# A change to a kernel

A Trainium2 kernel in raw Bass. Each change is traced through the code before it is run; then its result is given, and at the end why.

## The inputs

From the reference program:

~~~python
D_MODEL = 1024
BATCH = 1
SEQ = 1024
DEPTH = 1
GLA_HEADS = 4
GLA_DK = D_MODEL // 2
GLA_DV = D_MODEL
GLA_HEAD_DK = GLA_DK // GLA_HEADS
GLA_HEAD_DV = GLA_DV // GLA_HEADS
GLA_RANK = 16
GLA_TAU = 16.0
GLA_CHUNK = 64
LRU_WIDTH = D_MODEL
LRU_BLOCKS = 8
LRU_BLOCK_W = LRU_WIDTH // LRU_BLOCKS
CONV_WIDTH = 4
LRU_C = 8.0
PEER_HEADS = 8
PEER_NKEYS = 128
PEER_EXPERTS = PEER_NKEYS * PEER_NKEYS
PEER_DKEY = 256
PEER_HALF = PEER_DKEY // 2
PEER_TOPK = 16
PEER_TOKEN_BLOCK = 128
EPS = 1e-6
SPLIT_SIZES = (GLA_DK, GLA_DK, GLA_DV, GLA_DV, GLA_RANK, LRU_WIDTH, LRU_WIDTH, D_MODEL, D_MODEL)
D_IN = 2 * GLA_DK + 2 * GLA_DV + GLA_RANK + 2 * LRU_WIDTH + 2 * D_MODEL
kernel_name = 'hybrid_gla_rglru_peer_block'
_drawn_inputs = setup_inputs
def setup_inputs(seed: int = 0) -> dict:
    key = jax.random.key(seed)
    ks = jax.random.split(key, 26)
    D = D_MODEL
    nrm = jax.random.normal
    def gain(k, n):
        return 1.0 + 0.05 * nrm(k, (DEPTH, n), jnp.float32)
    lam_u = jax.random.uniform(ks[17], (DEPTH, LRU_WIDTH), jnp.float32, minval=0.9, maxval=0.999)
    lam_p = lam_u ** (1.0 / LRU_C)
    return {
        'x': nrm(ks[0], (BATCH, SEQ, D), jnp.float32),
        'c': nrm(ks[1], (BATCH, D), jnp.float32),
        'w_ada': 0.5 * D ** -0.5 * nrm(ks[2], (DEPTH, D, 6 * D), jnp.float32),
        'b_ada': 0.02 * nrm(ks[3], (DEPTH, 6 * D), jnp.float32),
        'norm_pre_mix': gain(ks[4], D),
        'norm_post_mix': gain(ks[5], D),
        'w_in': D ** -0.5 * nrm(ks[6], (DEPTH, D, D_IN), jnp.float32),
        'w_alpha': GLA_RANK ** -0.5 * nrm(ks[7], (DEPTH, GLA_RANK, GLA_DK), jnp.float32),
        'b_alpha': 0.1 * nrm(ks[8], (DEPTH, GLA_DK), jnp.float32),
        'gla_norm': gain(ks[9], GLA_DV),
        'conv_w': CONV_WIDTH ** -0.5 * nrm(ks[10], (DEPTH, CONV_WIDTH, LRU_WIDTH), jnp.float32),
        'conv_b': 0.02 * nrm(ks[11], (DEPTH, LRU_WIDTH), jnp.float32),
        'lru_w_a': LRU_BLOCK_W ** -0.5 * nrm(ks[12], (DEPTH, LRU_BLOCKS, LRU_BLOCK_W, LRU_BLOCK_W), jnp.float32),
        'lru_b_a': 0.02 * nrm(ks[13], (DEPTH, LRU_BLOCKS, LRU_BLOCK_W), jnp.float32),
        'lru_w_x': LRU_BLOCK_W ** -0.5 * nrm(ks[14], (DEPTH, LRU_BLOCKS, LRU_BLOCK_W, LRU_BLOCK_W), jnp.float32),
        'lru_b_x': 0.02 * nrm(ks[15], (DEPTH, LRU_BLOCKS, LRU_BLOCK_W), jnp.float32),
        'lru_lambda': jnp.log(lam_p) - jnp.log1p(-lam_p),
        'w_out': D ** -0.5 * nrm(ks[16], (DEPTH, D, D), jnp.float32),
        'norm_pre_ffn': gain(ks[18], D),
        'norm_post_ffn': gain(ks[19], D),
        'peer_w_query': D ** -0.5 * nrm(ks[20], (DEPTH, D, PEER_HEADS * PEER_DKEY), jnp.float32),
        'peer_sub_keys': PEER_HALF ** -0.5 * nrm(ks[21], (DEPTH, PEER_HEADS, 2, PEER_NKEYS, PEER_HALF), jnp.float32),
        'peer_u': D ** -0.5 * nrm(ks[22], (DEPTH, PEER_EXPERTS, D), jnp.float32),
        'peer_v': D ** -0.5 * nrm(ks[23], (DEPTH, PEER_EXPERTS, D), jnp.float32),
    }
def setup_inputs(seed=0):
    import zlib
    import numpy as np
    out = dict(_drawn_inputs(seed))
    spreads = {}
    factors = {'lru_b_a': 6.464, 'lru_b_x': 4.186, 'norm_post_ffn': 3.994}
    for name, (base, spread) in spreads.items():
        noise = np.random.default_rng([zlib.crc32(name.encode()), seed]).standard_normal(out[name].shape)
        drawn = base * np.exp(spread * noise) if base else spread * noise
        out[name] = jnp.asarray(drawn.astype(out[name].dtype))
    for name, factor in factors.items():
        out[name] = (out[name] * factor).astype(out[name].dtype)
    return out
~~~

## The kernel

This version passes the check below. Parts that the changes do not touch are left out, as marked.

~~~python
from contextlib import ExitStack
import concourse.bass as bass
from concourse import mybir
F32 = mybir.dt.float32
F32R = mybir.dt.float32r
U32 = mybir.dt.uint32
ALU = mybir.AluOpType
ACT = mybir.ActivationFunctionType
AX = mybir.AxisListType
P = 128
D = 1024
T = 1024
KC = D // P
TC = T // P
HALF = 512
EPS = 1e-6
HEADS, DK, DV, RANK = 4, 128, 256, 16
# ... lines 18 to 23 left out
PH, NK, TOPK = 8, 128, 16
# ... lines 25 to 27 left out
    def __init__(self, eng, sem, base=0):
        self.eng, self.sem, self.base, self.n, self.outer = eng, sem, base, 0, []
# ... lines 30 to 44 left out
def conditioning_and_lru(nc, ctx, keep, a, mod_dram, merged_dram):
    hh, hl, ident = keep["hh"], keep["hl"], keep["ident"]
    Q = 256
    CQ = Q // P
    MOD1 = 2 * D // Q
    with ExitStack() as scope:
        def sb(name, shape, dt=F32):
            return scope.enter_context(nc.sbuf_tensor(name, shape, dt))
        def sem(name):
            return ctx.enter_context(nc.semaphore(name))
# ... lines 55 to 59 left out
        mod = sb("mod_tile", [P, 2, Q])
# ... lines 61 to 63 left out
        cols = sb("cols1", [P, 2 * KC])
# ... lines 65 to 73 left out
        raw = arena[:, 0:KC * T].rearrange("p (k t) -> p k t", k=KC)
# ... lines 75 to 78 left out
        small_in, consts = sem("small_in"), sem("consts1")
# ... lines 80 to 89 left out
        cols_ready, h_out, hi_out, lo_out = sem("cols_ready"), sem("h_out"), sem("hi_out"), sem("lo_out")
# ... lines 91 to 103 left out
        def _(sp):
            def load_ada(m, s):
                sp.dma_start(ada[:, s], a["w_ada"][bass.ds(m, 1)].rearrange("o p k c -> p (o k) c")).then_inc(ada_in[s], 16)
                sp.dma_start(ada_bias[:, s], a["b_ada"][bass.ds(m, 1), :].broadcast_to([P, Q])).then_inc(ada_in[s], 16)
            sp.dma_start(cT[:], a["cT"]).then_inc(small_in, 16)
            sp.dma_start(gain[:], a["gain1"]).then_inc(small_in, 16)
            sp.dma_start(par[:], a["lru_par"]).then_inc(small_in, 16)
            sp.dma_start(ident[:], a["ident"]).then_inc(small_in, 16)
            for s in range(2):
                load_ada(s, s)
            with sp.Fori(1, MOD1 // 2) as g:
# ... lines 115 to 121 left out
            with sp.Fori(0, KC) as j:
# ... lines 123 to 126 left out
                for i in range(3):
                    sp.wait_ge(w_split, 3 * j + i + 1)
                    sp.dma_start(wt[:, i], a["w_lru"][bass.ds(j + 1, 1), i].rearrange("o p k c -> p (o k) c")).then_inc(w_in[i], 16)
                sp.wait_ge(p_gi, j + 1)
                sp.dma_start(wgate[:], a["lru_w"][bass.ds(j + 1, 1)].rearrange("o p g c -> p (o g) c")).then_inc(wg_in, 16)
# ... lines 132 to 135 left out
        def _(pool):
# ... lines 137 to 141 left out
            with pool.Fori(1, TC // 2) as q:
                for s in range(2):
                    pool.wait_ge(x_scaled, 2 * q + s - 1)
                    pool.sem_inc(pool_go, 1)
                    pool.dma_start(xt[:, s], a["x"][bass.ds(2 * q + s, 1)].rearrange("o p d -> (o p) d")).then_inc(x_in[s], 16)
            def split(i, j):
                pool.wait_ge(w_in[i], 16 * (j + 1))
                pool.wait_ge(projected[i], j)
                pool.sem_inc(pool_go, 1)
                g.tensor_copy(wh[:, i], wt[:, i]).then_inc(w_hi, 1)
                pool.wait_ge(w_hi, 3 * j + i + 1)
# ... lines 153 to 161 stand in the diff
                        for s in range(2):
                            pool.wait_ge(mod_out, MOD1 + 2 * j + s + 1)
                            pool.sem_inc(pool_go, 1)
                            pool.dma_start(mod_dram[:, bass.ds((2 * j + s) * Q, Q)], mod[:, s]).then_inc(mod_stored[s], 16)
# ... lines 166 to 168 left out
                pool.dma_start(merged_dram[:, bass.ds(j, 1), :].rearrange("p o t -> p (o t)"), lru[:]).then_inc(lru_stored, 16)
# ... lines 170 to 173 left out
        def _(act):
            S = nc.scalar
            act.wait_ge(small_in, 64)
            S.activation(cact[:], cT[:], ACT.Tanh, scale=0.5).then_inc(c_tanh, 1)
            act.wait_ge(par_abs, 1)
            S.activation(ptmp[:, 1], ptmp[:, 0], ACT.Exp, scale=-1.0).then_inc(par_exp, 1)
            act.wait_ge(consts, 2)
            def turned(c, s):
                act.wait_ge(x_turned, c + 1)
                S.activation(raw[:, :, bass.ds(c * P, P)], (ps_xl, ps_xg)[s][:].rearrange("p (k t) -> p k t", k=KC), ACT.Copy).then_inc(raw_out, 1)
            with act.Fori(0, TC // 2) as q:
                for s in range(2):
# ... lines 186 to 189 left out
                    S.activation(junk, xt[:, s], ACT.Square, scale=D ** -0.5, accum_out=ss[:, s:s + 1]).then_inc(x_sq, 1)
                    act.wait_ge(x_sq, c + 1)
                    S.activation(ss[:, s:s + 1], ss[:, s:s + 1], ACT.Sqrt, bias=eps[:]).then_inc(x_root, 1)
                    act.wait_ge(x_rstd, c + 1)
                    act.wait_ge(x_turned, c)
                    S.activation(xn, xt[:, s], ACT.Copy, scale=rstd[:, s:s + 1]).then_inc(x_scaled, 1)
                    turned(c, s)
# ... lines 197 to 203 stand in the diff
                act.wait_ge(projected[0], j + 1)
                act.wait_ge(xc_ready, j)
                S.activation(xlp[:, 3:3 + T], ps_xl[:], ACT.Copy).then_inc(xl_out, 1)
                act.wait_ge(projected[1], j + 1)
                act.wait_ge(lru_out, j)
                S.activation(xg, ps_xg[:], ACT.Copy).then_inc(xg_out, 1)
                act.wait_ge(pin_ready, j + 1)
                S.activation(tg, pin, ACT.Tanh, scale=GELU_B).then_inc(tg_out, 1)
                act.wait_ge(projected[2], j + 1)
                S.activation(tb, ps_gb[:], ACT.Tanh, scale=0.5).then_inc(tb_out, 1)
                act.wait_ge(p_gr, j + 1)
                act.wait_ge(parj_ready, j + 1)
                S.activation(tr, ps_gate[:], ACT.Tanh, scale=0.5, bias=parj[:, 5:6]).then_inc(tr_out, 1)
                act.wait_ge(p_gi, j + 1)
                S.activation(ti, ps_xl[:], ACT.Tanh, scale=0.5, bias=parj[:, 6:7]).then_inc(ti_out, 1)
                act.wait_ge(nla_ready, j + 1)
                S.activation(av, tr, ACT.Exp, scale=-1.0).then_inc(a_out, 1)
                S.activation(th, tr, ACT.Tanh).then_inc(th_out, 1)
                act.wait_ge(mu2_ready, j + 1)
                S.activation(mu, mu, ACT.Sqrt).then_inc(mu_root, 1)
        @block.tensor
        def _(pe):
# ... lines 226 to 229 left out
            pe.wait_ge(small_in, 64)
            with pe.Fori(0, TC // 2) as q:
# ... lines 232 to 241 left out
            pe.wait_ge(lo_out, KC)
            def project(ps, i, j, free):
                pe.wait_ge(w_split, 3 * j + i + 1)
                pe.wait_ge(free, j)
                for s in range(T // HALF):
                    cs = slice(s * HALF, (s + 1) * HALF)
# ... lines 248 to 250 left out
            with pe.Fori(0, KC) as j:
# ... lines 252 to 261 left out
                for s in range(T // HALF):
                    last = nc.tensor.matmul(ps_gate[:, s * HALF:(s + 1) * HALF], wgate[:, 0], xc[:, s * HALF:(s + 1) * HALF], start=True, stop=True)
                last.then_inc(p_gr, 1)
                pe.wait_ge(xl_out, j + 1)
                for s in range(T // HALF):
                    last = nc.tensor.matmul(ps_xl[:, s * HALF:(s + 1) * HALF], wgate[:, 1], xc[:, s * HALF:(s + 1) * HALF], start=True, stop=True)
                last.then_inc(p_gi, 1)
        @block.vector
        def _(dve):
# ... lines 271 to 273 left out
            def ada_sums(m, s, count):
# ... lines 275 to 277 left out
                for k in range(1, KC - 1):
                    step(v.scalar_tensor_tensor(ada_sum[:, s], ada[:, s, k], cact[:, k:k + 1], ada_sum[:, s], ALU.mult, ALU.add))
                v.scalar_tensor_tensor(ada_sum[:, s], ada[:, s, KC - 1], cact[:, KC - 1:KC], ada_sum[:, s], ALU.mult, ALU.add).then_inc(ada_ready, 1)
            def mod_tile(m, s):
                dve.wait_ge(ada_done, m + 1)
                v.tensor_tensor(mod[:, s], ada_banks[s], ada_bias[:, s], ALU.add).then_inc(mod_out, 1)
                dve.wait_ge(mod_out, m + 1)
            dve.wait_ge(small_in, 64)
# ... lines 286 to 288 left out
            step(v.tensor_scalar(cact[:], cact[:], 1.0, 0.5, ALU.add, ALU.mult))
            step(v.tensor_tensor(cact[:], cact[:], cT[:], ALU.mult))
            with dve.Fori(0, MOD1 // 2) as q:
                step.loop(q, 2 * (SUMS + 2))
                for s in range(2):
# ... lines 294 to 296 left out
                    v.reciprocal(rstd[:, s:s + 1], ss[:, s:s + 1]).then_inc(x_rstd, 1)
                    mod_tile(m, s)
                    step(v.tensor_tensor(diag.rearrange("p (k c) -> p k c", k=CQ), mod[:, s].rearrange("p (k c) -> p k c", k=CQ),
                                         ident[:].unsqueeze(1).broadcast_to([P, CQ, P]), ALU.mult))
# ... lines 301 to 306 stand in the diff
            step(v.tensor_tensor(ptmp[:, 2], ptmp[:, 1], ptmp[:, 3], ALU.mult))
            step(v.tensor_tensor(ptmp[:, 3], ptmp[:, 2], ptmp[:, 2], ALU.mult))
            step(v.tensor_scalar(ptmp[:, 4], ptmp[:, 3], 1.0 / 17, None, ALU.mult))
            for m in (15, 13, 11, 9, 7, 5, 3):
                step(v.scalar_tensor_tensor(ptmp[:, 4], ptmp[:, 4], 1.0 / m, ptmp[:, 3], ALU.add, ALU.mult))
            step(v.scalar_tensor_tensor(ptmp[:, 4], ptmp[:, 4], 1.0, ptmp[:, 2], ALU.add, ALU.mult))
            step(v.tensor_scalar(ptmp[:, 0], lam, -0.5 * SCAN_C, 0.0, ALU.mult, ALU.max))
# ... lines 314 to 322 stand in the diff
                step.loop(j, 2 * SUMS + 3 + 1 + 4 + 3)
                v.tensor_copy(parj[:], par[:, bass.ds(j * NPAR, NPAR)]).then_inc(parj_ready, 1)
                dve.wait_ge(xl_out, j + 1)
                dve.wait_ge(parj_ready, j + 1)
                step(v.tensor_scalar(xc, xlp[:, 3:3 + T], parj[:, 3:4], parj[:, 4:5], ALU.mult, ALU.add))
                step(v.scalar_tensor_tensor(xc, xlp[:, 2:2 + T], parj[:, 2:3], xc, ALU.mult, ALU.add))
                step(v.scalar_tensor_tensor(xc, xlp[:, 1:1 + T], parj[:, 1:2], xc, ALU.mult, ALU.add))
                v.scalar_tensor_tensor(xc, xlp[:, 0:T], parj[:, 0:1], xc, ALU.mult, ALU.add).then_inc(xc_ready, 1)
# ... lines 331 to 337 left out
                v.scalar_tensor_tensor(pin, pin, 1.0, xg, ALU.add, ALU.mult).then_inc(pin_ready, 1)
                dve.wait_ge(tr_out, j + 1)
                v.tensor_scalar(tr, tr, 1.0, parj[:, 7:8], ALU.add, ALU.mult).then_inc(nla_ready, 1)
# ... lines 341 to 343 left out
                v.scalar_tensor_tensor(mu, mu, 1.0, th, ALU.add, ALU.mult).then_inc(mu2_ready, 1)
                dve.wait_ge(ti_out, j + 1)
                step(v.scalar_tensor_tensor(ti, ti, 1.0, xc, ALU.add, ALU.mult))
                dve.wait_ge(tg_out, j + 1)
                step(v.scalar_tensor_tensor(tg, tg, 1.0, xg, ALU.add, ALU.mult))
                dve.wait_ge(tb_out, j + 1)
                step(v.scalar_tensor_tensor(tg, tb, 1.0, tg, ALU.add, ALU.mult))
                dve.wait_ge(mu_root, j + 1)
                step(v.scalar_tensor_tensor(mu, ti, 0.5, mu, ALU.mult, ALU.mult))
                step(v.tensor_tensor_scan(th, av, mu, 0.0, ALU.mult, ALU.add))
# ... lines 354 to 357 left out
def gated_linear_attention(nc, ctx, keep, a, merged_dram):
    hh, hl, ident = keep["hh"], keep["hl"], keep["ident"]
    TILES = 8
    NL = LEVELS + 1
    with ExitStack() as scope:
        def sb(name, shape, dt=F32):
            return scope.enter_context(nc.sbuf_tensor(name, shape, dt))
        def sem(name):
            return ctx.enter_context(nc.semaphore(name))
        ps_a = scope.enter_context(nc.psum_tensor("ps_a", [P, T], F32))
        ps_b = scope.enter_context(nc.psum_tensor("ps_b", [P, T], F32))
        ps_s = scope.enter_context(nc.psum_tensor("ps_s", [P, NL * P], F32))
# ... lines 370 to 384 left out
        V = sb("V", [P, TC, DV])
# ... lines 386 to 394 left out
        S = sb("S", [P, 2, P])
# ... lines 396 to 403 left out
        small_in, const = sem("small_in2"), sem("consts2")
# ... lines 405 to 409 left out
        z_done, q_done, k_done, v_done = sem("z_done"), sem("q_done"), sem("k_done"), sem("v_done")
# ... lines 411 to 413 left out
        q_out, k_out, v_out = sem("q_out"), sem("k_out"), sem("v_out")
# ... lines 415 to 419 left out
        s_done, s_masked, s_ready = sem("s_done"), sem("s_masked"), sem("s_ready")
        kt_done, kt_out = sem("kt_done"), sem("kt_out")
        o_done, up_done, state_out = sem("o_done"), sem("up_done"), sem("state_out")
# ... lines 423 to 428 left out
        def _(sp):
            sp.dma_start(w_al, a["w_al"]).then_inc(al_in, 16)
            sp.dma_start(masks[:], a["masks"]).then_inc(small_in, 16)
            sp.dma_start(hpar[:], a["head_par"]).then_inc(small_in, 16)
            def load_tile(n, s):
                sp.dma_start(wt[:, s], a["w_head"][bass.ds(n, 1)].rearrange("o p k c -> p (o k) c")).then_inc(wt_in[s], 16)
# ... lines 435 to 440 left out
            def head(h, last):
                for i in range(2, TILES if last else TILES + 2):
                    sp.wait_ge(w_split, TILES * h + i - 1)
                    load_tile(TILES * h + i, i % 2)
                    if i == 3 and not last:
                        sp.wait_ge(z_done, h + 1)
                        sp.dma_start(w_alpha[:], a["w_alpha"][bass.ds(h + 1, 1)].rearrange("o r c -> (o r) c")).then_inc(wal_in, 16)
# ... lines 448 to 456 left out
        def _(pool):
# ... lines 458 to 463 left out
            g.tensor_tensor(w_all[:], w_al, w_alh[:], ALU.subtract).then_inc(al_split, 1)
            def split(h, i):
# ... lines 466 to 470 left out
                g.tensor_tensor(wl[:, i % 4], wt[:, i % 2], wh[:, i % 4], ALU.subtract).then_inc(w_split, 1)
            def gate_tiles(h):
                for i, (used, count) in enumerate(((q_done, 1), (k_done, 1), (v_done, 2), (v_done, 2))):
# ... lines 474 to 477 left out
            with pool.Fori(0, HEADS - 1) as h:
# ... lines 479 to 484 left out
        def _(act):
            act.wait_ge(const, 1)
            act.wait_ge(al_done, 1)
            nc.scalar.activation(alow[:], ps_a[0:RANK, :], ACT.Copy).then_inc(al_out, 1)
            with act.Fori(0, HEADS) as h:
# ... lines 490 to 492 left out
                nc.scalar.activation(zl, ps_a[:], ACT.Abs, bias=hp[:, 0:1]).then_inc(z_abs, 1)
                act.wait_ge(z_abs, 2 * h + 1)
                nc.scalar.activation(zl, zl, ACT.Exp, scale=-1.0).then_inc(z_abs, 1)
                act.wait_ge(z_abs, 2 * h + 2)
                nc.scalar.activation(zl, zl, ACT.Ln, bias=1.0).then_inc(l_out, 1)
                act.wait_ge(q_done, h + 1)
                act.wait_ge(s_done, TC * h)
# ... lines 500 to 509 stand in the diff
                    act.wait_ge(diff_ready, NL * h + n + 1)
                    nc.scalar.activation(pairs[:, :, 0], pairs[:, :, 0], ACT.Exp, scale=-1.0 / TAU)
                    nc.scalar.activation(pairs[:, :, 1], pairs[:, :, 1], ACT.Exp, scale=1.0 / TAU).then_inc(exp_out, 1)
                act.wait_ge(diff_ready, NL * h + NL)
# ... lines 514 to 519 stand in the diff
                    act.wait_ge(rg_done, TC * h + u + 1)
                    if i < 2:
                        nc.scalar.activation(gate[:, i, s * HALF:(s + 1) * HALF], bank, ACT.Copy).then_inc(r_raw, 1)
                    if u >= 2:
                        act.wait_ge(gate_step, TC * h + u - 1)
                    nc.scalar.activation(tnh[:, s], bank, ACT.Tanh, scale=0.5).then_inc(rg_out, 1)
                for i, bank in enumerate((ps_t, ps_o)):
                    act.wait_ge(kt_done, 2 * h + i + 1)
                    nc.scalar.activation(kdT[:, 4 * i:4 * i + 4].rearrange("p c d -> p (c d)"), bank[:], ACT.Copy).then_inc(kt_out, 1)
                def turned_out(c):
                    act.wait_ge(ot_done, TC * h + c + 1)
                    nc.scalar.activation(oT[:, :, c * P:(c + 1) * P], ps_t[:, 0:2 * P].rearrange("p (v t) -> p v t", v=2), ACT.Copy).then_inc(ot_out, 1)
                for c in range(TC):
# ... lines 533 to 536 left out
                    nc.scalar.activation(junk[:], o, ACT.Square, scale=DV ** -0.5, accum_out=ss[:, c:c + 1]).then_inc(o_sq, 1)
                    act.wait_ge(o_sq, n + 1)
                    nc.scalar.activation(ss[:, c:c + 1], ss[:, c:c + 1], ACT.Sqrt, bias=eps[:]).then_inc(o_root, 1)
# ... lines 540 to 542 left out
                    nc.scalar.activation(on[:, c % 2], o, ACT.Copy, scale=rstd[:, c:c + 1]).then_inc(on_out, 1)
# ... lines 544 to 547 left out
        def _(pe):
            def project(out, w_h, w_l, halves=range(T // HALF)):
                for s in halves:
                    cs = slice(s * HALF, (s + 1) * HALF)
                    for kk in range(KC):
                        last = split_product(nc, out[:, cs], w_h[:, kk], w_l[:, kk], hh[:, kk, cs], hl[:, kk, cs], kk == 0, kk == KC - 1)
                return last
            pe.wait_ge(al_split, 1)
            project(ps_a[0:RANK], w_alh, w_all).then_inc(al_done, 1)
            pe.wait_ge(al_out, 1)
            with pe.Fori(0, HEADS) as h:
# ... lines 559 to 566 left out
                project(ps_b, wh[:, 0], wl[:, 0]).then_inc(q_done, 1)
# ... lines 568 to 570 left out
                project(ps_a, wh[:, 1], wl[:, 1]).then_inc(k_done, 1)
                pe.wait_ge(w_split, TILES * h + 4)
                for i, (bank, free) in enumerate(((ps_b, q_out), (ps_a, k_out))):
                    pe.wait_ge(free, h + 1)
                    for c in range(4 * i, 4 * i + 4):
                        ct = slice(c * P, (c + 1) * P)
                        for kk in range(KC):
                            last = split_product(nc, bank[:, (c % 4) * DV:(c % 4 + 1) * DV], hh[:, kk, ct], hl[:, kk, ct], wh[:, 2:4, kk], wl[:, 2:4, kk], kk == 0, kk == KC - 1)
                    last.then_inc(v_done, 1)
                def gate_half(u):
                    pe.wait_ge(w_split, TILES * h + 4 + u // 2 + 1)
                    if u < 2:
                        pe.wait_ge(v_out, 2 * h + 1)
                    else:
                        pe.wait_ge(rg_out, TC * h + u - 1)
                    project(ps_b, wh[:, u // 2], wl[:, u // 2], [u % 2]).then_inc(rg_done, 1)
                def scores(c):
                    cols = slice(c * P, (c + 1) * P)
                    bank = ps_s
                    if c >= 1:
                        pe.wait_ge(s_masked, TC * h + c)
                    if c == 0:
                        pe.wait_ge(x_ready, (LEVELS + 2) * (h + 1))
                    for n in range(LEVELS):
                        nc.tensor.matmul(bank[:, n * P:(n + 1) * P], X[:, n, cols], X[:, n, cols], start=True, stop=True)
                    nc.tensor.matmul(bank[:, LEVELS * P:], k[:, cols], q[:, cols], start=True, stop=True).then_inc(s_done, 1)
# ... lines 597 to 602 left out
                scores(0)
                for i, bank in enumerate((ps_t, ps_o)):
                    for c in range(4):
                        last = nc.tensor.transpose(bank[:, c * P:(c + 1) * P], kd[:, (4 * i + c) * P:(4 * i + c + 1) * P], ident[:])
                    last.then_inc(kt_done, 1)
                gate_half(0)
                for c in range(TC):
                    if c + 1 < TC:
                        scores(c + 1)
                    n = TC * h + c
                    bank = o_banks[c % 2]
                    pe.wait_ge(s_ready, n + 1)
                    if c >= 2:
                        pe.wait_ge(on_out, n - 1)
                    if c == 1:
                        pe.wait_ge(v_out, 2 * h + 2)
                    last = nc.tensor.matmul(bank, S[:, c % 2], V[:, c], start=True, stop=(c == 0))
                    if c == 0:
                        last.then_inc(o_done, 1)
                    else:
                        pe.wait_ge(state_out, n)
                        nc.tensor.matmul(bank, qe[:, c * P:(c + 1) * P], state[:], start=False, stop=True).then_inc(o_done, 1)
                    pe.wait_ge(kt_out, 2 * h + 2)
                    pe.wait_ge(state_out, n)
                    nc.tensor.matmul(ps_o[:, 0:DV], kdT[:, c], V[:, c], start=True, stop=True).then_inc(up_done, 1)
# ... lines 628 to 633 left out
        def _(dve):
            v = nc.vector
            step = Chain(dve, dve_step)
            dve.wait_ge(small_in, 32)
            dve.wait_ge(const, 2)
            with dve.Fori(0, HEADS) as h:
                step.loop(h, 2 + 4)
                v.tensor_copy(hp[:], hpar[:, bass.ds(h * 3, 3)]).then_inc(hp_ready, 1)
# ... lines 642 to 644 left out
                v.tensor_scalar(cum, ps_a[:], hp[:, 0:1], 0.0, ALU.add, ALU.min).then_inc(z_min, 1)
                dve.wait_ge(z_min, h + 1)
                dve.wait_ge(l_out, h + 1)
                step(v.tensor_tensor(zl, cum, zl, ALU.subtract))
                dve.wait_ge(z_min, h + 1)
                for c in range(TC):
                    ct = slice(c * P, (c + 1) * P)
                    last = v.tensor_tensor_scan(cum[:, ct], ones[:], zl[:, ct], 0.0, ALU.mult, ALU.add)
                step(last)
                dve.wait_ge(o_done, TC * h)
                for n in range(LEVELS):
# ... lines 656 to 658 left out
                    middle = c4[:, :, 0:1, half - 1:half].broadcast_to([P, nb, 2, half])
                    v.tensor_tensor(X[:, n].rearrange("p (b w t) -> p b w t", w=2, t=half), c4, middle, ALU.subtract).then_inc(diff_ready, 1)
                c3 = cum.rearrange("p (c t) -> p c t", t=P)
                v.tensor_tensor(kd[:].rearrange("p (c t) -> p c t", t=P), c3, c3[:, :, P - 1:P].broadcast_to([P, TC, P]), ALU.subtract).then_inc(diff_ready, 1)
# ... lines 663 to 673 left out
                def gate_half(u):
# ... lines 675 to 679 left out
                    v.scalar_tensor_tensor(part, tnh[:, u % 2], 1.0, part, ALU.add, ALU.mult).then_inc(gate_step, 1)
                def mask(c):
# ... lines 682 to 688 left out
                    v.tensor_reduce(S[:, c % 2], sm[:].rearrange("p (l t) -> p t l", l=NL), AX.X, ALU.add).then_inc(s_ready, 1)
                mask(0)
                for c in range(TC):
# ... lines 692 to 694 left out
                    dve.wait_ge(up_done, n + 1)
# ... lines 696 to 699 left out
                    else:
                        dve.wait_ge(state_out, n)
                        v.scalar_tensor_tensor(state[:], state[:], elast[:, c:c + 1], up, ALU.mult, ALU.add).then_inc(state_out, 1)
# ... lines 703 to 713 left out
def peer_block(nc, ctx, keep, a, mod_dram, merged_dram, out):
    ident = keep["ident"]
    R = 8
    GROUPS = TOPK // R
    VR = ND = 4
    with ExitStack() as scope:
        def sb(name, shape, dt=F32):
            return scope.enter_context(nc.sbuf_tensor(name, shape, dt))
        def sem(name):
            return ctx.enter_context(nc.semaphore(name))
        def psum(name, cols):
            return scope.enter_context(nc.psum_tensor(name, [P, cols], F32))
        ps_acc, ps_y, ps_h, ps_sc = psum("ps_acc", D), psum("ps_y", D), psum("ps_h", D), psum("ps_sc", HALF)
        Wk = sb("Wk", [P, KC, 2 * PH * NK])
        w_out = sb("w_out", [P, KC, D])
        mod = sb("mod", [P, 4 * D])
        mT = sb("mT", [P, KC, P])
        x2n, x2c = sb("x2n", [P, D]), sb("x2c", [P, D])
        h2n, h2c = sb("h2n", [P, D]), sb("h2c", [P, D])
        h2T = sb("h2T", [P, KC, P])
        yf = sb("yf", [P, D])
        ur, vr = sb("ur", [P, R, D]), sb("vr", [P, VR, D])
# ... lines 736 to 740 left out
        sc2 = sb("sc2", [P, 2, NK])
# ... lines 742 to 754 left out
        dots = sb("dots", [P, R])
        gel = sb("gel", [P, R])
        coef = sb("coef", [P, GROUPS, R])
        eps = sb("eps3", [P, 1])
        ss = sb("ss3", [P, 3])
        rstd = sb("rstd3", [P, 3])
        const, small_in = sem("consts3"), sem("small_in3")
        wout_in = sem("wout_in")
        wq_in = [sem("wq_in0"), sem("wq_in1")]
        wk_done, wk_out = sem("wk_done"), sem("wk_out")
        mod_ready = sem("mod_ready")
        x_in, m_in = sem("x_in3"), sem("m_in")
        y_done, y_sq, y_root, y_rstd, y_used = sem("y_done"), sem("y_sq"), sem("y_root"), sem("y_rstd"), sem("y_used")
        x2_ready, h2_ready, h2_turned, h2T_out, h2_copied = sem("x2_ready"), sem("h2_ready"), sem("h2_turned"), sem("h2T_out"), sem("h2_copied")
        sc_done, sc_used = sem("sc_done"), sem("sc_used")
# ... lines 770 to 772 left out
        v_in = [sem(f"v_in{r}") for r in range(VR)]
        u_used, v_used = sem("u_used"), sem("v_used")
        gel_ready, tanh_out, coef_ready, diag_out = sem("gel_ready"), sem("tanh_out"), sem("coef_ready"), sem("diag_out")
        acc_done, acc_out, f_root, f_rstd, f_ready, out_done = (sem(n) for n in ("acc_done", "acc_out", "f_root", "f_rstd", "f_ready", "out_done"))
        dve_step, dve_go = sem("dve_step3"), sem("dve_go3")
        block = scope.enter_context(nc.Block())
        half = lambda s: slice(s * HALF, (s + 1) * HALF)
        def group_at(G):
            return bass.ds(G % (2 * SLOTS // R) * R, R)
        @block.sync
        def _(sp):
            sp.dma_start(mod[:], mod_dram).then_inc(small_in, 16)
            for i, n in enumerate(("gain_post_mix", "gain_pre_ffn", "gain_post_ffn")):
                sp.dma_start(ur[:, 2 + i], a[n].broadcast_to([P, D])).then_inc(small_in, 16)
            def load_keys(g, s):
                sp.dma_start(vr[:, s], a["wqT"][g].rearrange("o p d -> (o p) d")).then_inc(wq_in[s], 16)
                sp.dma_start(vr[:, 2 + s, 0:NK], a["keysT"][g].rearrange("o p d -> (o p) d")).then_inc(wq_in[s], 16)
            def merged_tile(t):
                sp.dma_start(mT[:], merged_dram[:, :, bass.ds(t * P, P)]).then_inc(m_in, 16)
            def x_tile(t):
                sp.dma_start(x2n[:], a["x"][bass.ds(t, 1)].rearrange("o p d -> (o p) d")).then_inc(x_in, 16)
            def store_tile(t):
                sp.wait_ge(f_ready, t + 1)
                sp.dma_start(out[bass.ds(t, 1)].rearrange("o p d -> (o p) d"), yf[:]).then_inc(out_done, 16)
            merged_tile(0)
            sp.dma_start(w_out[:], a["w_out"]).then_inc(wout_in, 16)
            x_tile(0)
            for s in range(2):
                load_keys(slice(s, s + 1), s)
            with sp.Fori(0, PH - 1) as g:
                for s in range(2):
                    sp.wait_ge(wk_done, 2 * g + s + 1)
                    load_keys(bass.ds(2 * g + s + 2, 1), s)
            sp.wait_ge(y_done, 2)
            merged_tile(1)
            with sp.Fori(1, TC - 1) as t:
                sp.wait_ge(h2_copied, t)
                x_tile(t)
                sp.wait_ge(y_done, 2 * t + 2)
                merged_tile(t + 1)
                store_tile(t - 1)
            sp.wait_ge(h2_copied, TC - 1)
            x_tile(TC - 1)
# ... lines 816 to 819 left out
        def _(pool):
# ... lines 821 to 827 left out
            def gather_u(G, par, r, first=False):
# ... lines 829 to 831 left out
                pool.indirect_dma_start(ur[:, r], None, a["u"], bass.IndirectOffsetOnAxis(ap=uidx[:, par, r:r + 1], axis=0)).then_inc(u_in[r], 16)
            def gather_v(G, par, r):
                pool.wait_ge(v_used, R * G + r + 1)
                pool.sem_inc(pool_go, 1)
                pool.indirect_dma_start(vr[:, r % VR], None, a["v"], bass.IndirectOffsetOnAxis(ap=vidx[:, par, r:r + 1], axis=0)).then_inc(v_in[r % VR], 16)
            def both(G, par):
                copy_indices(G + 1, 1 - par, uidx, ucopy)
                copy_indices(G, par, vidx, vcopy)
                for r in range(R):
                    gather_u(G + 1, 1 - par, r)
                    gather_v(G, par, r)
            pool.wait_ge(mod_ready, 1)
            pool.wait_ge(wk_done, 2 * PH)
            pool.wait_ge(sel_ready, 1)
            copy_indices(0, 0, uidx, ucopy)
            for r in range(R):
                gather_u(0, 0, r, first=True)
            with pool.Fori(0, TC * PH - 1) as H:
                both(2 * H, 0)
                pool.wait_ge(sel_ready, H + 2)
                both(2 * H + 1, 1)
            last = 2 * TC * PH - 1
            both(last - 1, 0)
            copy_indices(last, 1, vidx, vcopy)
# ... lines 856 to 858 left out
        def _(act):
            S = nc.scalar
            act.wait_ge(const, 3)
            act.sem_inc(diag_out, R)
            def tile_norms(t, stored):
# ... lines 864 to 867 left out
                S.activation(junk, ps_y[:], ACT.Square, scale=D ** -0.5, accum_out=ss[:, 0:1]).then_inc(y_sq, 1)
                act.wait_ge(y_sq, 2 * t + 1)
                S.activation(ss[:, 0:1], ss[:, 0:1], ACT.Sqrt, bias=eps[:]).then_inc(y_root, 1)
                act.wait_ge(x2_ready, t + 1)
                S.activation(junk, x2n[:], ACT.Square, scale=D ** -0.5, accum_out=ss[:, 1:2]).then_inc(y_sq, 1)
                act.wait_ge(y_sq, 2 * t + 2)
                S.activation(ss[:, 1:2], ss[:, 1:2], ACT.Sqrt, bias=eps[:]).then_inc(y_root, 1)
            def tile_turned(t):
                act.wait_ge(h2_turned, t + 1)
                S.activation(h2T[:].rearrange("p k t -> p (k t)"), ps_h[:], ACT.Copy).then_inc(h2T_out, 1)
            def select_gates(n):
                act.wait_ge(negm_ready, n + 1)
                S.activation(ex[:], best[:], ACT.Exp, bias=negm[:], accum_out=esum[:]).then_inc(ex_out, 1)
            def experts(G, par):
                act.wait_ge(gel_ready, G + 1)
                S.activation(gel[:], gel[:], ACT.Tanh, scale=GELU_B).then_inc(tanh_out, 1)
                act.wait_ge(coef_ready, G + 1)
                for r in range(R):
                    act.wait_ge(v_used, R * G + r + 1)
                    S.activation(diag[:, r % ND], ident[:], ACT.Copy, scale=coef[:, par, r:r + 1]).then_inc(diag_out, 1)
            def finish(t):
                act.wait_ge(acc_done, t + 1)
                act.wait_ge(out_done, 16 * t)
                S.activation(yf[:], ps_acc[:], ACT.Square, scale=D ** -0.5, accum_out=ss[:, 2:3]).then_inc(f_root, 1)
                act.wait_ge(f_root, 2 * t + 1)
                S.activation(yf[:], ps_acc[:], ACT.Copy).then_inc(acc_out, 1)
                S.activation(ss[:, 2:3], ss[:, 2:3], ACT.Sqrt, bias=eps[:]).then_inc(f_root, 1)
            def take_tile(t):
                act.wait_ge(h2_ready, t + 1)
                act.wait_ge(f_ready, t)
                S.activation(x2c[:], x2n[:], ACT.Copy)
                act.wait_ge(u_used, SLOTS * t)
                S.activation(h2c[:], h2n[:], ACT.Copy).then_inc(h2_copied, 1)
            def head(H, select=True):
                for s in range(GROUPS):
                    experts(GROUPS * H + s, s)
                if select:
                    select_gates(H + 2)
            tile_norms(0, None)
            with act.Fori(0, 2 * PH) as g:
                act.wait_ge(wk_done, g + 1)
                S.activation(Wk[:, :, bass.ds(g * NK, NK)], ps_h[:].rearrange("p (k n) -> p k n", k=KC), ACT.Copy).then_inc(wk_out, 1)
            tile_turned(0)
            take_tile(0)
            for n in range(2):
                select_gates(n)
            with act.Fori(0, TC - 1) as t:
                with act.Fori(0, 2) as h:
                    head(PH * t + h)
                tile_norms(t + 1, t)
                with act.Fori(2, PH - 2) as h:
                    head(PH * t + h)
                tile_turned(t + 1)
                with act.Fori(PH - 2, PH) as h:
                    head(PH * t + h)
                finish(t)
                take_tile(t + 1)
            with act.Fori(PH * (TC - 1), PH * TC - 2) as H:
                head(H)
            for H in range(PH * TC - 2, PH * TC):
# ... lines 928 to 930 left out
        def _(pe):
            pe.sem_inc(v_used, VR)
            def tile_half(t, s):
                pe.wait_ge(m_in, 16 * (t + 1))
                pe.wait_ge(y_used, t)
                for k in range(KC):
                    last = nc.tensor.matmul(ps_y[:, bass.ds(s * HALF, HALF)], mT[:, k], w_out[:, k, bass.ds(s * HALF, HALF)], start=(k == 0), stop=(k == KC - 1))
                last.then_inc(y_done, 1)
            def tile_turn(t):
                pe.wait_ge(h2_ready, t + 1)
                pe.wait_ge(h2T_out, t)
                for k in range(KC):
                    last = nc.tensor.transpose(ps_h[:, k * P:(k + 1) * P], h2n[:, k * P:(k + 1) * P], ident[:])
                last.then_inc(h2_turned, 1)
            def scores(n, t, h):
                pe.wait_ge(h2T_out, t + 1)
                pe.wait_ge(sc_used, n)
                for k in range(KC):
                    last = nc.tensor.matmul(ps_sc[:, 0:2 * NK], h2T[:, k], Wk[:, k, bass.ds(h * 2 * NK, 2 * NK)], start=(k == 0), stop=(k == KC - 1))
                last.then_inc(sc_done, 1)
            def edge(start):
                for s in range(2):
                    last = nc.tensor.matmul(ps_acc[:, half(s)], zero[:], zero[:, 0:1].broadcast_to([P, HALF]), start=start, stop=not start, skip_group_check=True)
                return last
            def experts(G):
                for r in range(R):
                    pe.wait_ge(diag_out, R * (G + 1) + r + 1)
                    pe.wait_ge(v_in[r % VR], 16 * (R // VR * G + r // VR + 1))
                    for s in range(2):
                        last = nc.tensor.matmul(ps_acc[:, half(s)], diag[:, r % ND], vr[:, r % VR, half(s)], start=False, stop=False, skip_group_check=True)
                    last.then_inc(v_used, 1)
            def head(H):
                for s in range(GROUPS):
                    experts(GROUPS * H + s)
            pe.wait_ge(const, 3)
            pe.wait_ge(wout_in, 16)
            for s in range(2):
                tile_half(0, s)
            with pe.Fori(0, PH) as g:
                for s in range(2):
                    pe.wait_ge(wq_in[s], 32 * (g + 1))
                    pe.wait_ge(wk_out, 2 * g + s)
                    for k in range(KC):
                        last = nc.tensor.matmul(ps_h[:, k * P:(k + 1) * P], vr[:, s, k * P:(k + 1) * P], vr[:, 2 + s, 0:NK], start=True, stop=True)
                    last.then_inc(wk_done, 1)
            pe.wait_ge(wk_out, 2 * PH)
            tile_turn(0)
            for h in range(2):
                scores(h, 0, h)
            with pe.Fori(0, TC - 1) as t:
                pe.wait_ge(acc_out, t)
                edge(True)
                with pe.Fori(0, 2) as h:
                    scores(PH * t + h + 2, t, h + 2)
                    tile_half(t + 1, h)
                    head(PH * t + h)
                with pe.Fori(2, PH - 2) as h:
                    scores(PH * t + h + 2, t, h + 2)
                    head(PH * t + h)
                tile_turn(t + 1)
                with pe.Fori(PH - 2, PH) as h:
                    scores(PH * t + h + 2, t + 1, h - (PH - 2))
                    head(PH * t + h)
# ... lines 994 to 996 left out
            with pe.Fori(0, PH - 2) as h:
                scores(PH * (TC - 1) + h + 2, TC - 1, h + 2)
                head(PH * (TC - 1) + h)
            for H in range(PH * TC - 2, PH * TC):
# ... lines 1001 to 1003 left out
        def _(dve):
            v = nc.vector
            step = Chain(dve, dve_step)
            g1, shift2, scale2, g2 = (mod[:, i * D:(i + 1) * D] for i in range(4))
            dve.wait_ge(small_in, 64)
            dve.wait_ge(const, 3)
            step(v.tensor_tensor(g1, g1, ur[:, 2], ALU.mult))
            step(v.scalar_tensor_tensor(scale2, scale2, 1.0, ur[:, 3], ALU.add, ALU.mult))
            v.tensor_tensor(g2, g2, ur[:, 4], ALU.mult).then_inc(mod_ready, 1)
            dve.wait_ge(mod_ready, 1)
            def tile_norms(t):
# ... lines 1015 to 1021 left out
                v.tensor_tensor(x2n[:], x2n[:], h2n[:], ALU.add).then_inc(x2_ready, 1)
# ... lines 1023 to 1027 left out
                v.tensor_tensor(h2n[:], h2n[:], shift2, ALU.add).then_inc(h2_ready, 1)
# ... lines 1029 to 1070 left out
            def experts(G, par):
# ... lines 1072 to 1077 left out
                v.scalar_tensor_tensor(gel[:], gel[:], 1.0, dots[:], ALU.add, ALU.mult).then_inc(gel_ready, 1)
# ... lines 1079 to 1082 left out
            def finish(t):
# ... lines 1084 to 1088 left out
                v.tensor_tensor(yf[:], yf[:], x2c[:], ALU.add).then_inc(f_ready, 1)
# ... lines 1090 to 1122 left out
def build(nc, a, out):
    with ExitStack() as ctx:
        merged_dram = nc.dram_tensor("merged_scratch", (P, KC, T), F32, kind="Internal").ap()
        mod_dram = nc.dram_tensor("mod_scratch", (P, 4 * D), F32, kind="Internal").ap()
        keep = {"ident": ctx.enter_context(nc.sbuf_tensor("ident", [P, P], F32)),
                "pool_go": ctx.enter_context(nc.semaphore("pool_go"))}
        with nc.sbuf_tensor("hh", [P, KC, T], F32R) as hh, nc.sbuf_tensor("hl", [P, KC, T], F32R) as hl:
# ... lines 1130 to 1182 left out
~~~

## The check

Each version is built for the chip and then run in the instruction-level simulator with its race detector on. The run must end, and the outputs must be finite and agree with the reference within bounds. A version can fail by a data race, a semaphore race, a deadlock, NaN or inf, wrong values, a read of memory that it has not written, or a refusal by the build. The simulator fills memory that was never written with NaN and refuses most reads of bytes that still belong to an earlier tile. The race detector takes semaphore waits and drains, with what follows from them, as order. Queue order serves between TensorE's matmuls and transposes, except in the row-tile case below; on another engine it does not order a compute instruction's write after an earlier compute instruction's read, whatever the distance. It also counts as data races, when nothing orders them, two engines on one PSUM bank and 32-partition quadrant, reads included; two matmuls from different row tiles of one tiling mode into one bank and quadrant; and two Pool instructions in which different Q7 cores both read or both write the same 16 partitions, the cores being counted from each operand's start partition. A wait on an engine's compute instruction covers its earlier compute instructions. Most reads of SBUF or PSUM bytes last written under another tensor's name are refused, padding included.

## Change 1, to the kernel above

~~~diff
--- before.py
+++ after.py
@@ -153,9 +153,6 @@
                 g.tensor_tensor(wl[:, i], wt[:, i], wh[:, i], ALU.subtract).then_inc(w_split, 1)
             for i in range(3):
                 split(i, 0)
-            for k in range(KC):
-                pool.wait_ge(h_out, k + 1)
-                g.tensor_copy(hh[:, k], raw[:, k]).then_inc(hi_out, 1)
             with pool.Fori(0, KC) as j:
                 for i in range(3):
                     if i == 2:
@@ -197,7 +194,7 @@
             act.wait_ge(cols_ready, 1)
             act.wait_ge(raw_out, TC)
             for k in range(KC):
-                S.activation(raw[:, k], raw[:, k], ACT.Identity, scale=cols[:, KC + k:KC + k + 1], bias=cols[:, k:k + 1]).then_inc(h_out, 1)
+                S.activation(hh[:, k], raw[:, k], ACT.Identity, scale=cols[:, KC + k:KC + k + 1], bias=cols[:, k:k + 1]).then_inc(hi_out, 1)
             act.wait_ge(consts, 3)
             act.wait_ge(lo_out, KC)
             with act.Fori(0, KC) as j:
@@ -301,6 +298,12 @@
                     step(v.tensor_reduce(cols[:, bass.ds(m * CQ, CQ)], diag.rearrange("p (k c) -> p k c", k=CQ), AX.X, ALU.add))
             step.end(MOD1 // 2)
             v.scalar_tensor_tensor(cols[:, KC:], cols[:, KC:], 1.0, gain[:], ALU.add, ALU.mult).then_inc(cols_ready, 1)
+            dve.wait_ge(cols_ready, 1)
+            for k in range(KC):
+                dve.wait_ge(hi_out, k + 1)
+                v.tensor_scalar(raw[:, k], raw[:, k], cols[:, KC + k:KC + k + 1], cols[:, k:k + 1], ALU.mult, ALU.add).then_inc(h_out, 1)
+                dve.wait_ge(h_out, k + 1)
+                v.tensor_tensor(hl[:, k], raw[:, k], hh[:, k], ALU.subtract).then_inc(lo_out, 1)
             dve.wait_ge(par_exp, 1)
             step(v.tensor_scalar(ptmp[:, 2], ptmp[:, 1], 2.0, None, ALU.add))
             step(v.reciprocal(ptmp[:, 3], ptmp[:, 2]))
@@ -314,9 +317,6 @@
             step(v.scalar_tensor_tensor(lam, ptmp[:, 4], SCAN_C, ptmp[:, 0], ALU.mult, ALU.add))
             halves = par[:].rearrange("p (j q) -> p j q", q=NPAR)[:, :, 5:7]
             step(v.tensor_scalar(halves, halves, 0.5, None, ALU.mult))
-            for k in range(KC):
-                dve.wait_ge(hi_out, k + 1)
-                v.tensor_tensor(hl[:, k], raw[:, k], hh[:, k], ALU.subtract).then_inc(lo_out, 1)
             dve.wait_ge(lo_out, KC)
             v.memset(xlp[:, 0:3], 0.0).then_inc(consts, 1)
             with dve.Fori(0, KC) as j:
@@ -500,10 +500,6 @@
                 nc.scalar.activation(q[:], ps_b[:], ACT.Copy, scale=DK ** -0.5).then_inc(q_out, 1)
                 act.wait_ge(k_done, h + 1)
                 nc.scalar.activation(k[:], ps_a[:], ACT.Copy).then_inc(k_out, 1)
-                act.wait_ge(up_done, TC * h)
-                for i, bank in enumerate((ps_b, ps_a)):
-                    act.wait_ge(v_done, 2 * h + i + 1)
-                    nc.scalar.activation(V[:, i * 4:(i + 1) * 4].rearrange("p c d -> p (c d)"), bank[:], ACT.Copy).then_inc(v_out, 1)
                 for n in range(LEVELS):
                     half = P >> (n + 1)
                     pairs = X[:, n].rearrange("p (b w t) -> p b w t", w=2, t=half)
@@ -514,6 +510,10 @@
                 nc.scalar.activation(kd[:], kd[:], ACT.Exp, scale=-1.0 / TAU).then_inc(exp_out, 1)
                 nc.scalar.activation(qe[:], cum, ACT.Exp, scale=1.0 / TAU).then_inc(exp_out, 1)
                 nc.scalar.activation(elast[:], cum.rearrange("p (c t) -> p c t", t=P)[:, :, P - 1], ACT.Exp, scale=1.0 / TAU).then_inc(exp_out, 1)
+                act.wait_ge(up_done, TC * h)
+                for i, bank in enumerate((ps_b, ps_a)):
+                    act.wait_ge(v_done, 2 * h + i + 1)
+                    nc.scalar.activation(V[:, i * 4:(i + 1) * 4].rearrange("p c d -> p (c d)"), bank[:], ACT.Copy).then_inc(v_out, 1)
                 def gate_half(u):
                     i, s = u // 2, u % 2
                     bank = ps_b[:, s * HALF:(s + 1) * HALF]
~~~

### Trace

1. Hunks in order.
 - Pool loses its eight `h_out` waits and the copies `raw` to `hh`.
 - ACT's Identity now writes `hh[:, k]` and increments `hi_out`.
 - DVE gains, after `cols_ready`, a loop that waits on `hi_out`, rewrites `raw[:, k]`, increments `h_out`, and writes `hl[:, k]` with `lo_out`.
 - The old DVE `hl` loop goes.
 - In the attention part, ACT's two copies of `V` out of `ps_b` and `ps_a` leave their place before the level exps.
 - They return after the `elast` exp, with their `up_done` and `v_done` waits.

2. Is `raw` safe between ACT and DVE? At k=0 ACT reads `raw[:, 0]` after `raw_out` reaches 8 and increments `hi_out` to 1. DVE waits for 1, then overwrites `raw[:, 0]` in place. At k=4 the wait is 5; at k=7 it is 8. Each DVE write follows the ACT read of that slice, and ACT's earlier writes are covered by the same increment. `dve.wait_ge(h_out, k + 1)` covers the reread, and `hi_out` covers `hh`. Closed by those two waits.

3. Are `cols` and the chain intact? `dve.wait_ge(cols_ready, 1)` precedes DVE's scalar reads, and ACT has its own wait. The new instructions do not use `step`, so chain counts stay. `hi_out` now has one incrementer, ACT, and `h_out` one, DVE. ACT's earlier waits on `par_abs` and `consts` 2 come before its tile loop, so they do not depend on the new DVE block. No cycle is visible.

4. Are the operands legal and the values equal? Output is written as F32R by ACT from fp32 SBUF; the Trainium skill does not say how that engine rounds to F32R. `hl` is the DVE value less `hh`, so the pair still sums to DVE's `raw`; a fused rounding on ACT changes only the remainder. Scalars are `[P, 1]` fp32 in SBUF. Later arena users sit behind `lo_out` 8 on PE, ACT and DVE, and `lo_out` follows both readers.

5. Can the moved `V` copies deadlock? PE projects v after `q_out` and `k_out`, which ACT still issues early. The exps need `diff_ready` from DVE. PE's order is v products, `scores(0)`, the kd transposes, then `gate_half(0)`, which waits `v_out` 2h+1. ACT reaches the copies without needing `gate_half(0)`. No cycle. For head 1, `up_done` 8 protects the old `V`.

6. What did the old place order besides `V`? Formerly the copy of `ps_a` preceded every `exp_out`. If the omitted DVE lines link `exp_out` to `x_ready`, PE's `x_ready` wait in `scores(0)` covered both copies. Now every `exp_out` increment precedes both copies, so that path covers neither.

7. Which waits remain before the first output matmul? For h=0, c=0: `gate_half(0)` waits `v_out` 1, covering only the `ps_b` copy and V chunks 0 to 3. `scores(1)` waits `s_masked` 1 and the matmul waits `s_ready` 1, both following DVE's `mask(0)`. `if c == 1: pe.wait_ge(v_out, 2 * h + 2)` and `kt_out` 2 come after the c=0 matmul into `o_banks[0]`. V[:, 0] is covered, but the second copy, reading all of `ps_a`, is not.

8. Does `o_banks[0]` lie in `ps_a`? Its definition is left out. `ps_a` and `ps_b` take two banks each. `k,q` without decay is exact only on the diagonal, suggesting seven levels and so two banks for `ps_s`. `ps_t` and `ps_o` supply 512 columns each. That fills the eight banks per partition the Trainium skill's PSUM page gives. `ps_t` and `ps_o` hold kd transposes until `kt_out`, awaited only after the c=0 matmul; `ps_b` carries the gate halves; `ps_s` the next scores. `ps_a` is the bank pair left, inferred and not printed.

9. Then at c=0 PE writes a `ps_a` bank while ACT may still read it for the second `v_out`. `s_ready` derives from scores and the exps, not from that copy, unless an omitted line adds a wait. For h=1 the same holds: `v_out` 3 is awaited, 4 is not. The PSUM page names a TensorE write and a ScalarE read in one bank and quadrant as a collision.

10. Weighing: the `hh`/`hl` rewrite is closed by its semaphores. The moved copies strip the order between the `ps_a` copy and the c=0 output matmul; only the omitted `o_banks` definition or an omitted wait could clear it. The forecast is a data race on PSUM, with a pass the main alternative.

Verdict before the run: it fails with a data race (chance of passing: 27 in 100).

### Result

The version failed with a data race.

~~~text
PsumBankConflict: PSUM bank conflict (core 0): PE WRITE(ps_a) and the earlier Activation READ(ps_a) both use PSUM bank 0, partitions 0-31, and nothing orders them: the earlier instruction is Activation instruction #139 and engine PE is only synchronized with Activation instructions through #138.
Prior Instruction I-1369 : ACT Activation wait:S[v_done]>=R[Activation_tmp_1313] out=[dt.float32@V_set+1024:[[2048, 128], [1, 1024]]] in=[dt.float32@ps_a_set:[[1024, 128], [1, 1024]], 0, 1, 0] func=ActivationFunctionType.Copy  update:S[v_out]++1
Current Instruction I-1903 :  PE Matmult wait:S[s_ready]>=R[PE_tmp_1541] out=[dt.float32@ps_a_set:[[1024, 128], [1, 256]]] in=[dt.float32@V_set:[[2048, 128], [1, 256]], dt.float32@S_set:[[256, 128], [1, 128]]] start_tensor_calc=True stop_tensor_calc=True tile_size=(128, 128) tile_position=(0, 0)  update:S[o_done]++1
~~~

## Trying a fix

Steps 7 and 9 found it: I-1369, the ACT copy of `ps_a` into `V_set+1024`, is Activation #139; I-1903, the first output matmul, writes `ps_a` while PE is synchronized only through #138. The repair must supply `v_out` 2h+2 at c=0, keeping the moved copies.

~~~diff
--- before.py
+++ after.py
@@ -615,5 +615,5 @@
                     if c >= 2:
                         pe.wait_ge(on_out, n - 1)
-                    if c == 1:
+                    if c == 0:
                         pe.wait_ge(v_out, 2 * h + 2)
                     last = nc.tensor.matmul(bank, S[:, c % 2], V[:, c], start=True, stop=(c == 0))
~~~

At c=0 PE now waits for both `V` copies before any output matmul touches `ps_a`, and every later chunk follows in queue order. The count is the one formerly awaited at c=1. ACT's second copy needs only the exps, `up_done` of earlier heads and `v_done`, all issued by then, so no cycle appears. The remaining risk is a later fault hidden by this one, such as an order the early copies lent to a left-out line. Chance of passing: 87 in 100.

The patched version passed the check.

The pass confirms that awaiting `v_out` 2h+2 at c=0 closes the fault with no deadlock; the patched version was not run on a chip. It cures: the first writer of `ps_a` now follows the copy that reads it. It gives up only the overlap of that copy with the c=0 matmul. The "must" before the patch is too strong: a wait on `kt_out` 2h+2 ahead of the c=0 matmul would give the order too, since ACT increments it after both `V` copies (not run).

## Why change 1 failed

The deciding rule is the check's and that of the Trainium skill's PSUM page: two engines on one bank and quadrant need an order, reads included. In the passing kernel both copies preceded the exps; likely `exp_out`, through left-out DVE lines, reached PE by `x_ready` and `s_ready` and covered them. That page reports PSUM_COLLISION and mostly wrong reads when such accesses overlap, and a late copy would also read overwritten `ps_a`, so a run on the chip can give wrong values (not run).

The trace in hindsight. The forecast was right, and by the real cause: steps 7 and 9 are the deciding steps that hold. Step 8 reached `o_banks[0]` in `ps_a` by elimination, with `ps_s` sized from a level count that is not printed; the message settles that the matmul writes `ps_a`, not the size of `ps_s`. Step 6 rested on left-out DVE lines between `exp_out` and `x_ready`; the message agrees that no path covered the `ps_a` copy. Steps 2 to 4 found no fault in the `hh`/`hl` rewrite and step 5 no deadlock in the moved copies; the patched version keeps both and passes.

To carry over. When a copy out of PSUM is moved later on its engine, list what its old place ordered on other engines, and check that the next writer of that bank is ordered after the last copy that reads it: for instance by that copy's increment, by that of a later compute instruction of the same engine, or by a chain of waits from either. An earlier copy's increment does not cover a later copy.
